# A change to a kernel

A Trainium2 kernel in raw Bass. Each change is traced through the code before it is run; then its result is given, and at the end why.

## The inputs

From the reference program:

~~~python
D_MODEL = 1024
BATCH = 1
SEQ = 256
DEPTH = 1
SC_WIDTH = D_MODEL // 4
SC_GROUPS = 4
SC_KERNEL = 3
SB_HEAD_DIM = 64
SB_HEADS = (D_MODEL // 4) // SB_HEAD_DIM
SB_WIDTH = SB_HEADS * SB_HEAD_DIM
SB_BLOCK = 128
SSM_INNER = D_MODEL // 2
SSM_HEAD_DIM = 64
SSM_HEADS = SSM_INNER // SSM_HEAD_DIM
SSM_GROUPS = 2
SSM_STATE = 64
SSM_CONV = 4
SSM_CHUNK = 256
SSM_CONV_DIM = SSM_INNER + 2 * SSM_GROUPS * SSM_STATE
N_BRANCH = 3
FFN_HIDDEN = -(-8 * D_MODEL // (3 * 256)) * 256
NORM_EPS = 1e-6
N_MOD = 6
PROJ_SIZES = (SC_WIDTH, SC_WIDTH, SC_WIDTH,
              SB_WIDTH, SB_WIDTH, SB_WIDTH,
              SSM_INNER, SSM_CONV_DIM, SSM_HEADS,
              D_MODEL, D_MODEL, D_MODEL)
IN_PROJ = sum(PROJ_SIZES)
MIX_WIDTH = D_MODEL
ATTN_WIDTH = MIX_WIDTH // 2
POOL_WIDTH = MIX_WIDTH - ATTN_WIDTH
N_HEADS = 8
HEAD_DIM = ATTN_WIDTH // N_HEADS
DILATED_BRANCHES = ((128, 1), (512, 4), (2048, 16))
MAX_SPAN = 2048
Q_BLOCK = 128
POOL_WINDOWS = (2, 4, 8, 16)
def setup_inputs(seed=0):
    out = dict(first_inputs(seed))
    for name, value in second_inputs(seed + 1).items():
        if name != "x":
            out[name + "_2"] = value
    return out
def setup_inputs(seed=0):
    import zlib
    import numpy as np
    out = dict(_drawn_inputs(seed))
    spreads = {}
    factors = {'ssm_conv_b': 8.0,
     'ssm_d': 6.394,
     'ssm_norm_w': 4.662,
     'b_ada_2': 5.412,
     'norm1_g_2': 5.341,
     'pool_scale_2': 3.599,
     'norm2_g_2': 3.697}
    for name, (base, spread) in spreads.items():
        noise = np.random.default_rng([zlib.crc32(name.encode()), seed]).standard_normal(out[name].shape)
        drawn = base * np.exp(spread * noise) if base else spread * noise
        out[name] = __import__('jax').numpy.asarray(drawn.astype(out[name].dtype))
    for name, factor in factors.items():
        out[name] = (out[name] * factor).astype(out[name].dtype)
    return out
~~~

## The kernel

This version passes the check below. Parts that the changes do not touch are left out, as marked.

~~~python
from contextlib import ExitStack
import numpy as np
import concourse.bass as bass
from concourse import mybir
ALU = mybir.AluOpType
ACT = mybir.ActivationFunctionType
F32 = mybir.dt.float32
F32R = mybir.dt.float32r
U32 = mybir.dt.uint32
X = mybir.AxisListType.X
P = 128
D = 1024
T = 256
NT = T // P
KC = D // P
# ... lines 16 to 26 left out
ORDER = [("xbc", j) for j in range(3)] + [("sc", j) for j in range(3)] + [("qk", 0), ("qk", 1), ("v", 0)]
ORDER += [("z", 0), ("z", 1)] + [("gl", j) for j in range(12)]
ORDER += [("br", j) for j in range(4)] + [("wo", j) for j in range(4)]
ORDER += [("gu", 0), ("gu", 1)]
for _i in range(1, PAIRS):
# ... lines 32 to 43 stand in the diff
MOD_READS = [8, 20, 48]
def DONE(kind, j):
    return AT[kind, j] + 1
SMALL = {}
_at = 0
# ... lines 49 to 57 left out
def build(nc, stream, mod_w, small, x, band, final_g, expert_u, expert_v, out):
    with ExitStack() as ctx:
# ... lines 60 to 68 left out
        def cut(t, at, *dims):
            n = int(np.prod(dims))
            v = t[:, at:at + n]
            if len(dims) == 2:
                return v.rearrange("p (a b) -> p a b", a=dims[0])
            if len(dims) == 3:
                return v.rearrange("p (a b c) -> p a b c", a=dims[0], b=dims[1])
            return v
# ... lines 77 to 81 left out
        areaB = sb("areaB", 9728)
        sm = sb("small", SMALL_N)
        x_sb = sb("x_sb", NT * D)[:, :].rearrange("p (t d) -> p t d", t=NT)
        xn = sb("xn", NT * D)[:, :].rearrange("p (t d) -> p t d", t=NT)
        hT = sb("hT", KC * T)[:, :].rearrange("p (k t) -> p k t", k=KC)
        mT_flat = sb("mT", KC * T)
        mT = mT_flat[:, :].rearrange("p (k t) -> p k t", k=KC)
        diag = sb("diag", D)
        gate_row = sb("gate_row", D)
# ... lines 91 to 94 left out
        stat = sb("stat", 64)
        dtb = sb("dtb", 192)
        ps = ctx.enter_context(nc.psum_tensor("ps", [P, 8, 512], F32))
        BM, BX = 2, 7
        B3 = 3
        def c_(name, a=0, b=None):
            lo, hi = SMALL[name]
# ... lines 102 to 124 left out
        sbl = cut(areaB, 0, 4, 384)
        sba = cut(areaB, 1536, 4, 384)
        decay = cut(areaB, 3072, 8, 384)
        a_rep = cut(areaB, 6144, 16, P)
        x_tok = cut(areaB, 8192, NT, 512)
        yb = cut(areaB, 9216, 2, T)
        yc = cut(areaB, 0, 4, T)
        ysq = cut(areaB, 1536, 4, T)
        prod = [cut(areaB, 3072 + 512 * n, 2, T) for n in range(6)]
# ... lines 134 to 137 left out
        w_lo = [rounded(f"w_lo{s}", "areaB", s * UNIT, UNIT) for s in range(RING)]
        hT_h, hT_l = rounded("hT_h", "mT", 0, KC, T), rounded("hT_l", "hT", 0, KC, T)
        qk2 = cut(areaA, 0, 8, T)
        v2 = cut(areaA, 2048, NT, 512)
        u2 = cut(areaA, 3072, NT, 512)
        band_sb = cut(areaA, 4096, NT, 4, T)
        pooled = cut(areaA, 6144, 4, T)
        pexp = cut(areaB, 0, 4, 384)
        pnrm = cut(areaB, 1536, 4, 384)
        pT = cut(areaB, 3072, 4, 384)
        score = cut(areaA, 0, 512)
        rest = cut(areaA, 1024, 4, P)
        cand = cut(areaA, 1536, NT, 256)
        cand_rest = cut(areaA, 2048, NT, 256)
        onehot = [cut(areaA, 512, NT * TOPK, TOPK), cut(areaA, 2560, NT * TOPK, TOPK)]
        qh = cut(areaA, 3072, 2, 512)
        y_acc = [cut(areaA, 4096, D), cut(areaA, 5120, D)]
# ... lines 155 to 171 left out
        unit_done = sem("unit_done")
        dve_step, act_step = sem("dve_step"), sem("act_step")
        c_silu = sem("c_silu")
        sq_sum, mean_sq, root = sem("sq_sum"), sem("mean_sq"), sem("root")
        xn_ready, x_T, col_ready, hT_act, hT_dve = (sem("xn_ready"), sem("x_T"), sem("col_ready"), sem("hT_act"),
                                                    sem("hT_dve"))
        evac = sem("evac")
# ... lines 179 to 191 left out
        res_done = sem("res_done")
# ... lines 193 to 196 left out
        at_s, at_max, at_exp, at_p, at_T, at_pT, at_pv, at_o = (
            sem("at_s"), sem("at_max"), sem("at_exp"), sem("at_p"), sem("at_T"), sem("at_pT"), sem("at_pv"),
            sem("at_o"))
        at_read = sem("at_read")
        pool_mm, pool_ev, pool_out, pool_y = sem("pool_mm"), sem("pool_ev"), sem("pool_out"), sem("pool_y")
# ... lines 202 to 217 left out
        class Steps:
            def __init__(self, eng, s):
                self.eng, self.s, self.n = eng, s, 0
            def __call__(self, ins):
                ins.then_inc(self.s, 1)
                self.n += 1
            def wait(self, back=0):
                self.eng.wait_ge(self.s, self.n - back)
        block = ctx.enter_context(nc.Block())
        @block.sync
        def _(sp):
            n_c = SMALL["c2"][1]
            sp.dma_start(sm[:, 0:n_c], small[:, 0:n_c]).then_inc(c_in, 16)
            sp.dma_start(x_sb, x).then_inc(x_in, 16)
# ... lines 232 to 235 left out
            def load(i, s, split):
                if split:
                    sp.wait_ge(lo_dve, RING * i + (s - RING + 1 - SPLIT0))
                    sp.wait_ge(lo_pool, RING * i + (s - RING + 1 - SPLIT0))
                else:
                    sp.wait_ge(unit_done, RING * i + (s - RING + 1))
# ... lines 242 to 256 left out
            for t in range(NT):
                sp.wait_ge(out_ready, t + 1)
                sp.dma_start(out[t * P:(t + 1) * P, :], xn[:, t, :]).then_inc(out_done, 16)
            sp.wait_ge(out_done, 16 * NT)
        @block.tensor
        def _(pe):
# ... lines 263 to 279 left out
            def gemm_T(w, bank, rhs):
                for b in range(2):
                    for k in range(KC):
                        at = (b * KC + k) * P
                        last = mm(ps[:, bank, b * T:(b + 1) * T], w[:, at:at + P], rhs[:, k, :],
                                  start=(k == 0), stop=(k == KC - 1))
                return last
            def parts(kind, j):
                u = AT[kind, j]
                pe.wait_ge(lo_dve, u - SPLIT0 + 1)
                pe.wait_ge(lo_pool, u - SPLIT0 + 1)
                return w_hi[u % RING], w_lo[u % RING]
            def mm3(o, lhs, rhs, start, stop, **kw):
                mm(o, lhs[1], rhs[0], start=start, stop=False, **kw)
                mm(o, lhs[0], rhs[1], start=False, stop=False, **kw)
                return mm(o, lhs[0], rhs[0], start=False, stop=stop, **kw)
            hT_parts = (hT_h, hT_l)
            def gemm3_T(w, bank):
                for b in range(2):
                    for k in range(KC):
                        at = (b * KC + k) * P
                        last = mm3(ps[:, bank, b * T:(b + 1) * T], [v[:, at:at + P] for v in w],
                                   [v[:, k, :] for v in hT_parts], k == 0, k == KC - 1)
                return last
            evacs = [0]
            def bank_free():
                n = evacs[0]
                evacs[0] += 1
                if n >= 2:
                    pe.wait_ge(evac, n - 1)
                return n % 2
            def proj_T(kind, j):
# ... lines 312 to 325 stand in the diff
                    pe.wait_ge(hT_lo, 4 * n)
                else:
                    pe.wait_ge(hT_act, 4 * n + 4)
            def broadcast_row(n):
                for h in range(2):
                    pe.wait_ge(diag_ready, n + 1)
                    if 2 * n + h > 0:
# ... lines 333 to 346 stand in the diff
            transposes(0)
            mod_units(*range(2, 8))
            hT_wait(0)
            for j in range(3):
                proj_T("xbc", j)
            for t in range(NT):
                for k in range(KC):
                    last = mm(ps[:, BX, 8 * t:8 * t + 8], hT[:, k, t * P:(t + 1) * P],
                              c_("w_dt", 8 * k, 8 * k + 8), start=(k == 0), stop=(k == KC - 1))
# ... lines 356 to 361 left out
            bank = bank_free()
            for t in range(NT):
                for k in range(KC):
                    last = mm(ps[:, bank, t * T:(t + 1) * T], hT[:, k, t * P:(t + 1) * P], w[:, k * T:(k + 1) * T],
                              start=(k == 0), stop=(k == KC - 1))
            last.then_inc(unit_done, 1)
            def sb_scores(h, part, stop):
                r = slice(64 * (h % 2), 64 * (h % 2) + 64)
                q, k = qk[r, h // 2, :], qk[r, 2 + h // 2, :]
                if part == 0:
                    return mm(ps[:, B3 + h, 0:T], k[:, 0:P], q[:, :], start=True, stop=stop)
                return mm(ps[:, B3 + h, T:T + P], k[:, P:T], q[:, P:T], start=True, stop=stop)
            mod_units(8, 9)
            pe.wait_ge(evac, 8)
# ... lines 376 to 382 left out
            for j in range(12):
# ... lines 384 to 411 left out
                if j == 6:
                    pe.wait_ge(acs_read, 1)
                    pe.wait_ge(sb_att, 1)
                    pe.wait_ge(evac, 9)
                    for h in range(4):
# ... lines 417 to 419 left out
                        last = mm(o[:, P:T], v1[:, 1, 64 * h:64 * h + 64], sba[:, h, T:T + P], start=False, stop=True,
                                  skip_group_check=True)
                    last.then_inc(sb_out, 1)
                    pe.wait_ge(a_ready, 2)
                    lo = SMALL["tri"][0]
                    for h in range(8):
                        o = ps[:, B3 + h // 2, (h % 2) * T:(h % 2) * T + T]
                        mm(o, a_rep[:, h, :], sm[:, lo:lo + T], start=True, stop=True)
                        last = mm(o[:, P:T], a_rep[:, 8 + h, :], c_("tri"), start=False, stop=True,
                                  skip_group_check=True)
# ... lines 430 to 438 left out
                if j == 8:
                    pe.wait_ge(w_ready, 16)
                    for h in range(8):
# ... lines 442 to 445 left out
                        last = mm(o[:, P:T], x_tok[:, 1, 64 * h:64 * h + 64], decay[:, h, T:T + P], start=False, stop=True,
                                  skip_group_check=True)
# ... lines 448 to 462 left out
            for j in range(4):
# ... lines 464 to 476 left out
                last.then_inc(unit_done, 1)
# ... lines 478 to 484 left out
            def gate_up(j, bank):
                gemm3_T(parts("gu", j), bank).then_inc(unit_done, 1)
            def down(w, first, final):
                for f in range(2):
                    for t in range(NT):
                        for n in range(2):
                            cols_f = slice(f * D + 512 * n, f * D + 512 * n + 512)
                            last = mm3(ps[:, B3 + 2 * n + t, :],
                                       [v[:, f, t * P:(t + 1) * P] for v in (hid_h, hid_l)],
                                       [v[:, cols_f] for v in w], first and f == 0, final and f == 1,
                                       skip_group_check=True)
                last.then_inc(unit_done, 1)
# ... lines 497 to 505 left out
            with pe.Fori(2, PAIRS) as i:
                def parts_of(n):
                    u0 = AT["gu", 4] + n
                    pe.wait_ge(lo_dve, 3 * i + (u0 - SPLIT0 + 1 - 6))
                    pe.wait_ge(lo_pool, 3 * i + (u0 - SPLIT0 + 1 - 6))
# ... lines 511 to 513 left out
                gemm3_T(w, 0).then_inc(unit_done, 1)
                for n in range(2):
                    pe.wait_ge(mod_summed, 2 * i + (25 + n))
                    mod_sum_over_partitions(n, [ps[:, BM, bass.ds(4 * i + (48 + 2 * n + b), 1)] for b in range(2)])
                w = parts_of(1)
                pe.wait_ge(hid_ready, 2 * i)
                down(w, False, False)
                gemm3_T(parts_of(2), 1).then_inc(unit_done, 1)
# ... lines 522 to 528 stand in the diff
            evacs[0] = 24
            for j in range(4):
                w = parts("qk2", j)
# ... lines 532 to 538 stand in the diff
                        for k in range(4):
                            kk = 4 * j + k
# ... lines 541 to 548 stand in the diff
                    h = 4 * b + n
                    r = slice(64 * (h % 2), 64 * (h % 2) + 64)
                    q, k = qk2[r, h // 2, :], qk2[r, 4 + h // 2, :]
                    mm(ps[:, B3 + n, 0:P], q[:, 0:P], k[:, 0:P], start=True, stop=True)
                    last = mm(ps[:, B3 + n, P:384], q[:, P:T], k[:, :], start=True, stop=True)
                last.then_inc(at_s, 1)
            flat = ps[:, :, :].rearrange("p b n -> p (b n)")
# ... lines 556 to 563 stand in the diff
                        last = nc.tensor.transpose(flat[:, at:at + P], pnrm[:, n, P * m:P * m + P], c_("ident"))
                last.then_inc(at_T, 1)
            def att_values(b):
                pe.wait_ge(at_pT, b + 1)
                if b:
                    pe.wait_ge(at_o, b)
                else:
                    pe.wait_ge(row_ready, 6)
                for n in range(4):
                    h = 4 * b + n
                    r = slice(64 * (h % 2), 64 * (h % 2) + 64)
                    o = ps[r, BX, (n // 2) * T:(n // 2) * T + T]
                    mm(o, v2[:, 0, 64 * h:64 * h + 64], pT[:, n, 0:T], start=True, stop=True)
                    last = mm(o[:, P:T], v2[:, 1, 64 * h:64 * h + 64], pT[:, n, T:384], start=False, stop=True,
# ... lines 578 to 583 stand in the diff
                mm(o, u2[:, 0, g * P:(g + 1) * P], band_sb[:, 0, g, :], start=True, stop=True)
# ... lines 585 to 606 stand in the diff
            hT_wait(3)
            def sub_scores(h):
                pe.wait_ge(evac, 31 + h + 1)
                if h >= 4:
                    pe.wait_ge(s_ready, h - 3)
                for t in range(NT):
                    for p in range(2):
                        last = mm(ps[:, B3 + h % 4, (2 * t + p) * P:(2 * t + p + 1) * P],
# ... lines 615 to 617 left out
            for h in range(HEADS):
                w = arrived("wq", h)
                if h >= 2:
                    pe.wait_ge(evac, 31 + h - 1)
                gemm_T(w, h % 2, hT).then_inc(unit_done, 1)
                if h:
                    sub_scores(h - 1)
                else:
                    broadcast_row(5)
            sub_scores(HEADS - 1)
        @block.scalar
        def _(act):
            step = Steps(act, act_step)
            A = nc.scalar.activation
# ... lines 632 to 638 stand in the diff
                  ACT.Sqrt).then_inc(root, 1)
            def hT_part(n):
                for k in (0, 1, 4, 5):
                    act.wait_ge(x_T, KC // 2 * n + k // 2 + 1)
                    src = ps[:, B3 + k // 2, (k % 2) * T:(k % 2) * T + T]
                    if n < 3:
                        act.wait_ge(col_ready, (1, 3, 4)[n])
                        scale, bias = (cols[:, c + k:c + k + 1] for c in (16 * n, 16 * n + 8))
                        A(hT[:, k, :], src, ACT.Identity, scale=scale, bias=bias).then_inc(hT_act, 1)
                        if n in (1, 2):
                            A(hT_h[:, k, :], src, ACT.Identity, scale=scale, bias=bias).then_inc(hTh_act, 1)
                    else:
                        A(hT[:, k, :], src, ACT.Identity).then_inc(hT_act, 1)
            def copy_out(kind, j, dst, func=ACT.Identity, scale=1.0, bank=0, w=512):
                act.wait_ge(unit_done, DONE(kind, j))
                src = ps[:, bank, :].rearrange("p (b t) -> p b t", b=2)
                A(dst, src, func, scale=scale).then_inc(evac, 1)
            def split_hi(u, i=0):
                act.wait_ge(w_in[u % RING], i * 16 + 16 * (u // RING + 1))
                if u >= SPLIT0 + RING:
                    act.wait_ge(unit_done, i * RING + (u - RING + 1))
                A(w_hi[u % RING], slot[u % RING], ACT.Identity).then_inc(hi_ready, 1)
            def row_copy(n, dst):
                for h in range(2):
                    act.wait_ge(row_mm, 2 * n + h + 1)
                    A(dst[:, 512 * h:512 * h + 512], ps[:, BX, :], ACT.Identity).then_inc(row_ready, 1)
            act.wait_ge(c_in, 16)
            A(cols[:, 48:64], c_("c", 0, 16), ACT.Silu).then_inc(c_silu, 1)
            act.wait_ge(small_in, 16)
            A(dtb[:, 32:40], c_("a_log"), ACT.Exp).then_inc(a_exp, 1)
# ... lines 669 to 680 left out
            A(dtb[:, 64:80], dtb[:, 48:64], ACT.Exp, scale=-1.0).then_inc(dt_exp, 1)
            act.wait_ge(dt_one, 1)
            A(dtb[:, 96:112], dtb[:, 80:96], ACT.Ln).then_inc(dt_log, 1)
# ... lines 684 to 691 left out
            step.wait()
            step(A(sbl, sbl, ACT.Exp, scale=-1.0))
            step.wait()
            A(sbl, sbl, ACT.Ln, bias=1.0).then_inc(sb_log, 1)
            for b in range(6):
                act.wait_ge(conv_done, b + 1)
                A(xbc[:, b, :], xbc[:, b, :], ACT.Silu, bias=c_("ssm_b", b, b + 1)).then_inc(xbc_ready, 1)
# ... lines 699 to 701 left out
            for j in range(12):
                copy_out("gl", j, gates[:, 2 * j:2 * j + 2, :], func=ACT.Sigmoid, bank=n % 2)
                n += 1
                if j == 4:
                    act.wait_ge(sb_arg, 1)
                    A(sba, sba, ACT.Exp).then_inc(sb_att, 1)
                    for t in range(NT):
                        act.wait_ge(xs_T, t + 1)
                        A(x_tok[:, t, :], ps[:, BX, :], ACT.Identity).then_inc(x_tok_ready, 1)
                if j == 6:
                    act.wait_ge(sb_out, 1)
                    A(yb, ps[:, BX, :].rearrange("p (b t) -> p b t", b=2), ACT.Identity).then_inc(sb_y, 1)
                if j == 6:
                    for hh in range(2):
                        act.wait_ge(dec_arg, 8 * hh + 8)
                        A(decay[:, 4 * hh:4 * hh + 4, :], decay[:, 4 * hh:4 * hh + 4, :], ACT.Exp)\
                            .then_inc(dec_exp, 1)
                if j == 9:
                    act.wait_ge(yms, 1)
                    A(ysq[:, 0:2, :], ysq[:, 0:2, :], ACT.Sqrt).then_inc(yroot, 1)
            row_copy(0, gate_row)
            act.wait_ge(merged, 4)
            split_hi(SPLIT0)
            split_hi(SPLIT0 + 1)
            act.wait_ge(unit_done, DONE("wo", 3))
# ... lines 727 to 734 stand in the diff
            for f in range(2):
                act.wait_ge(unit_done, DONE("gu", f))
                A(sg[:, f, :], ps[:, f, 0:T], ACT.Silu).then_inc(silu_done, 1)
                split_hi(SPLIT0 + 3 + f)
            with act.Fori(1, PAIRS) as i:
                for f in range(2):
                    act.wait_ge(unit_done, 3 * i + (AT["gu", 2 + f] - 3 + 1))
                    act.wait_ge(hid_ready, 2 * i + (f - 1))
                    A(sg[:, f, :], ps[:, f, 0:T], ACT.Silu).then_inc(silu_done, 1)
                    if f == 0:
                        split_hi(SPLIT0 + 5 - 3, i)
                        split_hi(SPLIT0 + 6 - 3, i)
                    else:
                        split_hi(SPLIT0 + 7 - 3, i)
            row_copy(1, gate_row)
            act.wait_ge(unit_done, DONE("dn", PAIRS - 1))
# ... lines 751 to 758 stand in the diff
            for j in range(4):
# ... lines 760 to 769 stand in the diff
                    for t, (lo, hi) in enumerate(((0, P), (P, 384))):
                        A(pnrm[:, n, lo:hi], pexp[:, n, lo:hi], ACT.Exp, scale=0.125,
                          bias=stat[:, 4 * t + n:4 * t + n + 1]).then_inc(at_exp, 1)
            def pT_copy(b):
                act.wait_ge(at_T, b + 1)
                if b:
                    act.wait_ge(at_pv, b)
                A(pT, flat_ps[:, 0:1536].rearrange("p (a b) -> p a b", a=4), ACT.Identity).then_inc(at_pT, 1)
            def o_copy(b):
                act.wait_ge(at_pv, b + 1)
# ... lines 780 to 803 stand in the diff
                act.wait_ge(top_v, h + 1)
                A(gate_h, gate_h, ACT.Exp).then_inc(top_exp, 1)
            def gelu(h):
                act.wait_ge(row_used, ROWS * (2 * NT * h + NT + 1))
                A(now, now, ACT.Gelu).then_inc(gelu_done, 1)
            for h in range(HEADS + 1):
                if h < HEADS:
                    act.wait_ge(unit_done, DONE("wq", h))
                    if h >= 2:
                        act.wait_ge(s_mm, h - 1)
                    A(qh[:, h % 2, :], ps[:, h % 2, :], ACT.Identity).then_inc(evac, 1)
                if h == 0:
                    row_copy(5, gate_row)
                else:
# ... lines 818 to 820 left out
                    A(score, ps[:, B3 + (h - 1) % 4, :], ACT.Identity).then_inc(s_ready, 1)
                if h == 1:
                    gate_exp(0)
                if h == 2:
                    gelu(0)
                if h >= 3:
                    gate_exp(h - 2)
# ... lines 828 to 835 stand in the diff
            for m in range(MOD_EARLY):
                pool.dma_start(mod_place(m), mod_w[m]).then_inc(mod_arrived(m)[0], 16)
            def load_mods(m0, m1):
                with pool.Fori(m0 // 2, m1 // 2) as i:
# ... lines 840 to 851 left out
            def split_lo(u, i=0):
                s = u % RING
                pool.wait_ge(hi_ready, i * RING + (u - SPLIT0 + 1))
# ... lines 855 to 905 left out
        def _(dve):
            V = nc.vector
            step = Steps(dve, dve_step)
            def rstd(n, pieces):
                need = {0: 2, 1: 6, 2: 8, 3: 12, 4: 14, 5: 16, 6: 18}[n]
                dve.wait_ge(sq_sum, need)
                src = stat[:, 8 * (n % 4):8 * (n % 4) + 2]
                if pieces == 2:
                    step(V.tensor_tensor(stat[:, 8 * (n % 4) + 4:8 * (n % 4) + 6], src,
                                         stat[:, 8 * (n % 4) + 2:8 * (n % 4) + 4], ALU.add))
                    step.wait()
                    src = stat[:, 8 * (n % 4) + 4:8 * (n % 4) + 6]
# ... lines 918 to 922 left out
                step.wait()
                return r
            def normalise(n, r):
                for t in range(NT):
                    V.tensor_scalar(xn[:, t, :], x_sb[:, t, :], r[:, t:t + 1], None, ALU.mult).then_inc(xn_ready, 1)
            def hT_part(n):
                if n < 3:
                    dve.wait_ge(col_ready, (1, 3, 4)[n])
                for k in (2, 3, 6, 7):
                    dve.wait_ge(x_T, KC // 2 * n + k // 2 + 1)
                    src = ps[:, B3 + k // 2, (k % 2) * T:(k % 2) * T + T]
                    if n < 3:
                        scale, bias = (cols[:, c + k:c + k + 1] for c in (16 * n, 16 * n + 8))
                        ins = V.tensor_scalar(hT[:, k, :], src, scale, bias, ALU.mult, ALU.add)
                        if n in (1, 2):
                            step(ins)
                            step(V.tensor_scalar(hT_h[:, k, :], src, scale, bias, ALU.mult, ALU.add))
                            step.wait()
                            ins = V.tensor_tensor(hT_l[:, k, :], hT[:, k, :], hT_h[:, k, :].bitcast(F32),
                                                  ALU.subtract)
                        ins.then_inc(hT_dve, 1)
                    else:
                        V.tensor_copy(hT[:, k, :], src).then_inc(hT_dve, 1)
            def mod_products(places, vec, wait_for):
                o = [mod_sum[:, n * T:(n + 1) * T] for n in range(2)]
                for k in range(KC):
                    for n in range(2):
                        w = places[n].rearrange("p (k c) -> p k c", k=KC)[:, k, :]
                        if k == 0:
                            ins = V.tensor_scalar(o[n], w, vec[:, k:k + 1], None, ALU.mult)
                        else:
                            wait_for(1 if k < KC - 1 or n == 0 else 0)
                            ins = V.scalar_tensor_tensor(out=o[n], in0=w, scalar=vec[:, k:k + 1], in1=o[n],
# ... lines 956 to 958 left out
                        else:
                            ins.then_inc(mod_summed, 1)
            def split_lo(u, i=0):
                s = u % RING
                dve.wait_ge(hi_ready, i * RING + (u - SPLIT0 + 1))
                V.tensor_tensor(w_lo[s][:, 0:HALF], slot[s][:, 0:HALF], w_hi[s][:, 0:HALF].bitcast(F32),
                                ALU.subtract).then_inc(lo_dve, 1)
            def mod_units(m0, m1):
                for m in range(m0, m1, 2):
# ... lines 968 to 974 left out
                    for ins in mod_products([mod_place(m), mod_place(m + 1)], vec, step.wait):
                        step(ins)
            def modulation(m0, m1):
                dve.wait_ge(mod_used, m1)
                V.tensor_tensor(modT[:, 2 * m0:2 * m1], ps[:, BM, 2 * m0:2 * m1], c_("mod_b", 2 * m0, 2 * m1),
                                ALU.add).then_inc(mod_read, 1)
# ... lines 981 to 983 left out
            def spread(n, vec):
                if n:
                    dve.wait_ge(row_mm, 2 * n)
                V.tensor_tensor(diag3, ident8, vec.unsqueeze(2).to_broadcast([P, 8, P]), ALU.mult)\
# ... lines 988 to 1008 stand in the diff
            normalise(0, rstd(0, 1))
            mod_units(2, 8)
            modulation(0, 8)
            step(V.scalar_tensor_tensor(out=cols[:, 0:8], in0=modT[:, 8:16], scalar=1.0, in1=c_("g_pre_mix"),
                                        op0=ALU.add, op1=ALU.mult))
            step.wait()
# ... lines 1015 to 1017 left out
            for k in range(4):
                for b in range(6):
                    w = c_("ssm_w", 4 * b + k, 4 * b + k + 1)
                    if k == 0:
                        if b % 2 == 0:
                            dve.wait_ge(evac, b // 2 + 1)
                        step(V.tensor_scalar(xbc[:, b, :], xbc_raw[:, b, 0:T], w, None, ALU.mult))
                    else:
                        step.wait(5)
                        ins = V.scalar_tensor_tensor(out=xbc[:, b, :], in0=xbc_raw[:, b, k:k + T], scalar=w,
                                                     in1=xbc[:, b, :], op0=ALU.mult, op1=ALU.add)
                        if k < 3:
                            step(ins)
                        else:
                            ins.then_inc(conv_done, 1)
                if k == 2:
                    step.wait()
# ... lines 1035 to 1040 left out
            step.wait()
# ... lines 1042 to 1045 left out
            V.tensor_scalar(u, e, 1.0, None, ALU.add).then_inc(dt_one, 1)
# ... lines 1047 to 1050 left out
            step.wait()
# ... lines 1052 to 1056 left out
            step.wait()
            step(V.tensor_tensor(dt, lin, dtb[:, 160:176], ALU.add))
            step.wait()
# ... lines 1060 to 1066 left out
            dve.wait_ge(evac, 6)
            step(V.tensor_tensor(cx[:, :, 2:], sc[:, 2:4, :], sc[:, 4:6, :], ALU.mult))
            step.wait()
            for k in range(3):
                for b in range(2):
# ... lines 1072 to 1074 left out
                    else:
                        step.wait(1)
                        step(V.scalar_tensor_tensor(out=ya[:, b, :], in0=cx[:, b, k:k + T], scalar=w,
                                                    in1=ya[:, b, :], op0=ALU.mult, op1=ALU.add))
            step.wait()
# ... lines 1080 to 1086 left out
            step.wait()
# ... lines 1088 to 1098 left out
            for h in range(8):
                col = ps[:, B3 + h // 2, (h % 2) * T:(h % 2) * T + T]
                V.scalar_tensor_tensor(out=decay[:, h, 0:T], in0=col, scalar=dtb[:, 176 + h:177 + h],
                                       in1=c_("ssm_bias", 0, T), op0=ALU.subtract, op1=ALU.add).then_inc(dec_arg, 1)
# ... lines 1103 to 1119 left out
            step.wait()
            step(V.tensor_tensor(yc, yc, zg, ALU.mult))
            step.wait()
# ... lines 1123 to 1125 left out
            V.tensor_scalar(ysq[:, 0:2, :], ps[:, BX, :].rearrange("p (b t) -> p b t", b=2), 1.0 / (2 * P), EPS, ALU.mult,
                            ALU.add).then_inc(yms, 1)
            dve.wait_ge(yroot, 1)
            step(V.reciprocal(ysq[:, 0:2, :], ysq[:, 0:2, :]))
            step.wait()
            for b in range(4):
                ins = V.scalar_tensor_tensor(out=yc[:, b, :], in0=yc[:, b, :], scalar=c_("ssm_norm", b, b + 1),
                                             in1=ysq[:, b // 2, :], op0=ALU.mult, op1=ALU.mult)
                if b < 3:
                    step(ins)
            step.wait()
            ins.then_inc(yc_ready, 1)
            modulation(8, 20)
            step(V.tensor_tensor(modT[:, 16:24], modT[:, 16:24], c_("g_post_mix"), ALU.mult))
            step.wait()
            spread(0, modT[:, 16:24])
            step(V.scalar_tensor_tensor(out=cols[:, 16:24], in0=modT[:, 32:40], scalar=1.0, in1=c_("g_pre_ffn"),
                                        op0=ALU.add, op1=ALU.mult))
            V.tensor_copy(cols[:, 24:32], modT[:, 24:32]).then_inc(col_ready, 2)
            for j in range(4):
                dve.wait_ge(unit_done, DONE("br", j))
                if j == 0:
                    dve.wait_ge(evac, 23)
# ... lines 1149 to 1153 left out
                step.wait()
                step(V.tensor_tensor(pr[0], pr[0], pr[1], ALU.add))
                step.wait()
                V.tensor_tensor(mT[:, 2 * j:2 * j + 2, :], pr[0], pr[2], ALU.add).then_inc(merged, 1)
            mod_units(20, 24)
# ... lines 1159 to 1165 stand in the diff
                dve.wait_ge(silu_done, i * 2 + (f + 1))
                up = ps[:, f, T:2 * T]
                V.tensor_tensor(hid[:, f, :], sg[:, f, :], up, ALU.mult).then_inc(hid_step, 1)
                V.tensor_tensor(hid_h[:, f, :], sg[:, f, :], up, ALU.mult).then_inc(hid_step, 1)
# ... lines 1170 to 1172 left out
            split_lo(SPLIT0 + 2)
# ... lines 1174 to 1176 left out
            split_lo(SPLIT0 + 3)
            split_lo(SPLIT0 + 4)
            mod_units(26, 28)
            with dve.Fori(1, PAIRS) as i:
                split_lo(SPLIT0 + 5 - 3, i)
                dve.wait_ge(unit_done, 3 * i + (AT["dn", 0] - 3 + 1))
# ... lines 1183 to 1187 left out
                for ins in mod_products([mod_place(26), mod_place(27)], cols[:, 56:64],
                                        lambda n: dve.wait_ge(mod_step, 14 * i + (own[0] - n - 14))):
                    ins.then_inc(mod_step, 1)
                    own[0] += 1
                hidden(1, i)
                split_lo(SPLIT0 + 6 - 3, i)
                split_lo(SPLIT0 + 7 - 3, i)
            modulation(20, 48)
            step(V.tensor_tensor(modT[:, 40:48], modT[:, 40:48], c_("g_post_ffn"), ALU.mult))
            step(V.scalar_tensor_tensor(out=cols[:, 32:40], in0=modT[:, 56:64], scalar=1.0, in1=c_("norm1"),
                                        op0=ALU.add, op1=ALU.mult))
            step.wait()
# ... lines 1200 to 1206 stand in the diff
            for u in range(AT["qk2", 2], SPLIT0 + SPLITS):
                split_lo(u)
            V.scalar_tensor_tensor(out=modT[:, 80:88], in0=modT[:, 80:88], scalar=1.0, in1=c_("norm2"),
                                   op0=ALU.add, op1=ALU.mult).then_inc(col_ready, 2)
            for b in range(2):
# ... lines 1212 to 1214 left out
                for n in range(4):
                    slope = 2.0 ** (-(4 * b + n + 1))
                    ins = V.scalar_tensor_tensor(out=pexp[:, n, :], in0=c_("dist"), scalar=-8.0 * slope,
                                                 in1=ps[:, B3 + n, 0:384], op0=ALU.mult, op1=ALU.add)
                    if n < 3:
                        step(ins)
                ins.then_inc(at_read, 1)
                step.wait()
                dve.wait_ge(at_read, b + 1)
                mx = stat[:, 0:8]
                step(V.tensor_reduce(stat[:, 8:12], pexp[:, :, 0:P], X, ALU.max))
                step(V.tensor_reduce(stat[:, 12:16], pexp[:, :, P:384], X, ALU.max))
                step.wait()
                V.tensor_scalar(mx, stat[:, 8:16], -0.125, None, ALU.mult).then_inc(at_max, 1)
# ... lines 1229 to 1231 left out
                step(V.tensor_tensor(pnrm, pnrm, c_("count").unsqueeze(1).to_broadcast([P, 4, 384]), ALU.mult))
                step.wait()
                for t, (lo, hi) in enumerate(((0, P), (P, 384))):
                    step(V.tensor_reduce(stat[:, 16 + 4 * t:20 + 4 * t], pnrm[:, :, lo:hi], X, ALU.add))
                step.wait()
                step(V.reciprocal(stat[:, 16:24], stat[:, 16:24]))
                step.wait()
                for t, (lo, hi) in enumerate(((0, P), (P, 384))):
                    ins = V.tensor_tensor(pnrm[:, :, lo:hi], pnrm[:, :, lo:hi],
                                          stat[:, 16 + 4 * t:20 + 4 * t].unsqueeze(2).to_broadcast([P, 4, hi - lo]),
                                          ALU.mult)
                    if t == 0:
                        step(ins)
                step.wait()
                ins.then_inc(at_p, 1)
# ... lines 1247 to 1255 stand in the diff
            for t in range(NT):
                step(V.scalar_tensor_tensor(out=xn[:, t, :], in0=x_sb[:, t, :], scalar=r[:, t:t + 1],
                                            in1=scale_row[:, :], op0=ALU.mult, op1=ALU.mult))
            step.wait()
            for t in range(NT):
                V.tensor_tensor(xn[:, t, :], xn[:, t, :], shift_row[:, :], ALU.add).then_inc(xn_ready, 1)
            hT_part(3)
            n_step = [0]
            def own(ins):
                ins.then_inc(route_step, 1)
# ... lines 1266 to 1302 left out
            def route_pairs(h):
# ... lines 1304 to 1325 left out
                V.scalar_tensor_tensor(out=idx[:, bass.ds(NT * TOPK * h, NT * TOPK)], in0=pick[0], scalar=float(P),
                                       in1=pick[1], op0=ALU.mult, op1=ALU.add).then_inc(idx_ready, 1)
# ... lines 1328 to 1339 left out
            def weights(h):
                z = stat[:, 0:NT]
                dve.wait_ge(top_exp, h + 1)
                V.tensor_reduce(z, gate_h, X, ALU.add).then_inc(weigh_step, 1)
# ... lines 1344 to 1352 left out
            def weighted_sums(h, next_head=None):
                for t in range(NT):
                    if t and next_head is not None:
                        route_pairs(next_head)
                    for r in range(ROWS):
                        dve.wait_ge(row_in[r], h * (16 * 2 * NT) + 16 * (NT + t + 1))
                        dve.wait_ge(row_used, h * (2 * NT * ROWS) + (ROWS * (NT + t + 1) + r - 1))
                        y = (y_acc, y_alt)[r % 2][t]
                        V.scalar_tensor_tensor(out=y, in0=row[r], scalar=weight[:, t, r:r + 1], in1=y,
                                               op0=ALU.mult, op1=ALU.add).then_inc(row_used, 1)
                dve.wait_ge(row_used, h * (2 * NT * ROWS) + ROWS * (2 * NT + 1))
            for y in y_acc + y_alt:
                step(V.memset(y, 0.0))
            step.wait()
# ... lines 1367 to 1380 left out
            for t in range(NT):
                step(V.tensor_tensor(y_acc[t], y_acc[t], y_alt[t], ALU.add))
            step.wait()
            for t in range(NT):
# ... lines 1385 to 1398 stand in the diff
def _cols(v):
    return np.asarray(v).reshape(-1, P).T
def _t_units(w):
    w = w.reshape(KC, P, -1, 2, P).transpose(2, 1, 3, 0, 4)
# ... lines 1403 to 1406 left out
def _pair_blocks(w):
    k = w.shape[0] // P
    return w.reshape(k, P, KC // 2, 2, P).transpose(2, 1, 3, 0, 4).reshape(KC // 2, P, -1)
def _mod_units(w):
    return w.reshape(KC, P, -1, T).transpose(2, 1, 0, 3).reshape(-1, P, UNIT)
def _constants():
    p, c = np.arange(P)[:, None], np.arange(P)[None, :]
    key, wide = np.arange(P)[:, None], np.arange(T)[None, :]
    strict = np.concatenate([key < wide, key < np.arange(P)[None, :]], 1)
    loose = np.concatenate([key <= wide, key <= np.arange(P)[None, :]], 1)
    dist = np.concatenate([p - c, P + p - wide], 1)
# ... lines 1418 to 1493 left out
~~~

## The check

Each version is built for the chip and then run in the instruction-level simulator with its race detector on. The run must end, and the outputs must be finite and agree with the reference within bounds. A version can fail by a data race, a semaphore race, a deadlock, NaN or inf, wrong values, a read of memory that it has not written, or a refusal by the build. The simulator fills memory that was never written with NaN and refuses most reads of bytes that still belong to an earlier tile. The race detector takes semaphore waits and drains, with what follows from them, as order. Queue order serves between TensorE's matmuls and transposes, except in the row-tile case below; on another engine it does not order a compute instruction's write after an earlier compute instruction's read, whatever the distance. It also counts as data races, when nothing orders them, two engines on one PSUM bank and 32-partition quadrant, reads included; two matmuls from different row tiles of one tiling mode into one bank and quadrant; and two Pool instructions in which different Q7 cores both read or both write the same 16 partitions, the cores being counted from each operand's start partition. A wait on an engine's compute instruction covers its earlier compute instructions. Most reads of SBUF or PSUM bytes last written under another tensor's name are refused, padding included.

## Change 1, to the kernel above

~~~diff
--- before.py
+++ after.py
@@ -32,12 +32,12 @@
     ORDER += [("gu", 2 * _i), ("dn", _i - 1), ("gu", 2 * _i + 1)]
 ORDER += [("dn", PAIRS - 1)]
 ORDER += [("qk2", j) for j in range(4)] + [("v2", 0), ("v2", 1), ("u2", 0), ("u2", 1)]
-ORDER += [("wo2", j) for j in range(4)] + [("wq", j) for j in range(8)]
+ORDER += [("wo2", j) for j in (1, 3, 0, 2)] + [("wq", j) for j in range(8)]
 AT = {name: n for n, name in enumerate(ORDER)}
 UNITS = len(ORDER)
 ROUTE_STEPS = 5 * 4 + 1 + 5 * NT + 5 * 2
 SPLIT0 = AT["gu", 0]
-SPLITS = AT["wo2", 0] - SPLIT0
+SPLITS = AT["wo2", 1] - SPLIT0
 HALF = UNIT // 2
 MOD_EARLY = 8
 MODS = 48
@@ -312,14 +312,13 @@
                 w = arrived(kind, j)
                 gemm_T(w, bank_free(), hT).then_inc(unit_done, 1)
             def transposes(n):
-                for k in range(KC):
-                    for t in range(NT):
-                        if k == 0:
-                            pe.wait_ge(xn_ready, NT * n + t + 1)
+                for t in range(NT):
+                    pe.wait_ge(xn_ready, NT * n + t + 1)
+                    for k in range(KC):
                         last = nc.tensor.transpose(ps[:, B3 + k // 2, (k % 2) * T + t * P:(k % 2) * T + (t + 1) * P],
                                                    xn[:, t, k * P:(k + 1) * P], c_("ident"))
-                    if k % 2:
-                        last.then_inc(x_T, 1)
+                        if t == NT - 1 and k % 2:
+                            last.then_inc(x_T, 1)
             def hT_wait(n):
                 pe.wait_ge(hT_dve, 4 * n + 4)
                 if n in (1, 2):
@@ -333,14 +332,15 @@
                         pe.wait_ge(row_ready, 2 * n + h)
                     mm(ps[:, BX, :], c_("ones"), diag[:, 512 * h:512 * h + 512], start=True, stop=True)\
                         .then_inc(row_mm, 1)
-            def wide(kind, j, lhs, n_from_0=None):
+            def wide(kind, j, lhs, late_first=False):
                 w = arrived(kind, j)
                 bank = B3 + 2 * (j // 2)
                 for t in range(NT):
                     for k in range(4):
                         kk = 4 * (j % 2) + k
                         last = mm(ps[:, bank + t, :], lhs[:, kk, t * P:(t + 1) * P], w[:, 512 * k:512 * k + 512],
-                                  start=(kk == 0), stop=(kk == KC - 1))
+                                  start=(kk == (4 if late_first else 0)), stop=(kk == (3 if late_first else KC - 1)),
+                                  skip_group_check=late_first)
                 last.then_inc(unit_done, 1)
             pe.wait_ge(small_in, 16)
             mod_units(0, 1)
@@ -522,7 +522,7 @@
             pe.wait_ge(hid_ready, FB)
             down(parts("dn", PAIRS - 1), False, True)
             mod_units(46, 47)
-            pe.wait_ge(res_done, 1)
+            pe.wait_ge(res_done, 2)
             broadcast_row(1)
             transposes(2)
             hT_wait(2)
@@ -532,7 +532,7 @@
                 if j >= 2:
                     pe.wait_ge(evac, 23 + j - 1)
                 gemm3_T(w, j % 2).then_inc(unit_done, 1)
-            for kind, bank in (("v2", B3), ("u2", B3 + 2)):
+            def token_major(kind, bank):
                 for j in range(2):
                     w = parts(kind, j)
                     for t in range(NT):
@@ -541,8 +541,9 @@
                             last = mm3(ps[:, bank + t, :], [v[:, kk, t * P:(t + 1) * P] for v in hT_parts],
                                        [v[:, 512 * k:512 * k + 512] for v in w], kk == 0, kk == KC - 1)
                     last.then_inc(unit_done, 1)
+            token_major("v2", B3)
             def att_scores(b):
-                pe.wait_ge(evac, 31)
+                pe.wait_ge(evac, 29)
                 if b:
                     pe.wait_ge(at_read, b)
                 for n in range(4):
@@ -556,8 +557,10 @@
             def att_transposes(b):
                 pe.wait_ge(at_p, b + 1)
                 if b == 0:
-                    pe.wait_ge(pool_ev, 1)
+                    pe.wait_ge(evac, 31)
                     pe.wait_ge(mod_read, 3)
+                else:
+                    pe.wait_ge(pool_y, 1)
                 for n in range(4):
                     for m in range(3):
                         at = 384 * n + P * m
@@ -578,6 +581,12 @@
                               skip_group_check=True)
                 last.then_inc(at_pv, 1)
             att_scores(0)
+            pe.wait_ge(res_done, 4)
+            broadcast_row(2)
+            token_major("u2", 0)
+            att_transposes(0)
+            att_scores(1)
+            att_values(0)
             pe.wait_ge(band_in, 16)
             for g in range(4):
                 o = ps[:, g // 2, (g % 2) * T:(g % 2) * T + T]
@@ -585,22 +594,20 @@
                 last = mm(o[:, P:T], u2[:, 1, g * P:(g + 1) * P], band_sb[:, 1, g, P:T], start=False, stop=True,
                           skip_group_check=True)
             last.then_inc(pool_mm, 1)
-            pe.wait_ge(res_done, 2)
-            broadcast_row(2)
-            att_transposes(0)
-            att_scores(1)
-            att_values(0)
-            att_transposes(1)
-            att_values(1)
-            pe.wait_ge(at_pT, 2)
+            pe.wait_ge(pool_ev, 1)
             for g in range(4):
                 last = mm(ps[:, g // 2, (g % 2) * T:(g % 2) * T + T], c_("pool_w", g * P, (g + 1) * P),
                           pooled[:, g, :], start=True, stop=True)
             last.then_inc(pool_out, 1)
+            att_transposes(1)
+            pe.wait_ge(pool_y, 1)
+            pe.wait_ge(at_read, 2)
+            for j in (1, 3):
+                wide("wo2", j, mT, True)
+            att_values(1)
             pe.wait_ge(at_o, 2)
-            pe.wait_ge(pool_y, 1)
-            for j in range(4):
-                wide("wo2", j, mT)
+            for j in (0, 2):
+                wide("wo2", j, mT, True)
             for n in (3, 4):
                 broadcast_row(n)
             transposes(3)
@@ -632,7 +639,11 @@
             def squares(n, source, outs):
                 for m, (s, o) in enumerate(zip(source, outs)):
                     A(o, s, ACT.Square, accum_out=stat[:, 8 * (n % 4) + m:8 * (n % 4) + m + 1]).then_inc(sq_sum, 1)
-            sq_n = [0]
+            def residual_squares(n, m):
+                for t in range(NT):
+                    act.wait_ge(res_done, NT * (n - 1) + t + 1)
+                    A(xn[:, t, :], x_sb[:, t, :], ACT.Square, accum_out=stat[:, 8 * (m % 4) + t:8 * (m % 4) + t + 1])\
+                        .then_inc(sq_sum, 1)
             def square_root(n, w):
                 act.wait_ge(mean_sq, n + 1)
                 A(stat[:, 32 + 2 * (n % 8):32 + 2 * (n % 8) + w], stat[:, 48 + 2 * (n % 8):48 + 2 * (n % 8) + w],
@@ -727,8 +738,7 @@
             squares(1, [ps[:, B3 + b, :] for b in range(4)],
                     [xn[:, b % 2, 512 * (b // 2):512 * (b // 2) + 512] for b in range(4)])
             square_root(1, 2)
-            act.wait_ge(res_done, 1)
-            squares(2, [x_sb[:, t, :] for t in range(NT)], [xn[:, t, :] for t in range(NT)])
+            residual_squares(1, 2)
             square_root(2, 2)
             hT_part(1)
             split_hi(SPLIT0 + 2)
@@ -751,8 +761,7 @@
             squares(3, [ps[:, B3 + b, :] for b in range(4)],
                     [xn[:, b % 2, 512 * (b // 2):512 * (b // 2) + 512] for b in range(4)])
             square_root(3, 2)
-            act.wait_ge(res_done, 2)
-            squares(4, [x_sb[:, t, :] for t in range(NT)], [xn[:, t, :] for t in range(NT)])
+            residual_squares(2, 4)
             square_root(4, 2)
             split_hi(AT["qk2", 2])
             hT_part(2)
@@ -760,10 +769,11 @@
                 copy_out("qk2", j, qk2[:, 2 * j:2 * j + 2, :], bank=j % 2)
                 split_hi(AT["qk2", 3] + j)
             split_hi(AT["u2", 1])
-            for kind, dst, bank in (("v2", v2, B3), ("u2", u2, B3 + 2)):
+            def token_major(kind, dst, bank):
                 act.wait_ge(unit_done, DONE(kind, 1))
                 for t in range(NT):
                     A(dst[:, t, :], ps[:, bank + t, :], ACT.Identity).then_inc(evac, 1)
+            token_major("v2", v2, B3)
             def att_exp(b):
                 act.wait_ge(at_max, b + 1)
                 for n in range(4):
@@ -780,24 +790,24 @@
                 A(mT[:, 2 * b:2 * b + 2, :], ps[:, BX, :].rearrange("p (b t) -> p b t", b=2), ACT.Identity)\
                     .then_inc(at_o, 1)
             flat_ps = ps[:, :, :].rearrange("p b n -> p (b n)")
-            act.wait_ge(pool_mm, 1)
-            A(pooled, flat_ps[:, 0:1024].rearrange("p (a b) -> p a b", a=4), ACT.Identity).then_inc(pool_ev, 1)
             row_copy(2, gate_row)
             att_exp(0)
+            token_major("u2", u2, 0)
             pT_copy(0)
             att_exp(1)
             o_copy(0)
-            pT_copy(1)
-            o_copy(1)
+            act.wait_ge(pool_mm, 1)
+            A(pooled, flat_ps[:, 0:1024].rearrange("p (a b) -> p a b", a=4), ACT.Identity).then_inc(pool_ev, 1)
             act.wait_ge(pool_out, 1)
             for g in range(4):
                 A(mT[:, 4 + g, :], flat_ps[:, g * T:(g + 1) * T], ACT.Identity,
                   scale=c_("pool_scale", g, g + 1)).then_inc(act_step if g < 3 else pool_y, 1)
             step.n += 3
+            pT_copy(1)
+            o_copy(1)
             row_copy(3, scale_row)
             row_copy(4, shift_row)
-            act.wait_ge(res_done, 3)
-            squares(5, [x_sb[:, t, :] for t in range(NT)], [xn[:, t, :] for t in range(NT)])
+            residual_squares(3, 5)
             square_root(5, 2)
             hT_part(3)
             def gate_exp(h):
@@ -828,8 +838,7 @@
                     gelu(h - 2)
             gate_exp(HEADS - 1)
             gelu(HEADS - 1)
-            act.wait_ge(res_done, 4)
-            squares(6, [x_sb[:, t, :] for t in range(NT)], [xn[:, t, :] for t in range(NT)])
+            residual_squares(4, 6)
             square_root(6, 2)
         @block.gpsimd
         def _(pool):
@@ -988,21 +997,17 @@
                     .then_inc(diag_ready, 1)
             def residual(n, r, rows):
                 dve.wait_ge(row_ready, rows)
-                for b in range(4):
-                    t, lo = b % 2, 512 * (b // 2)
-                    src = ps[:, B3 + b, :]
-                    if r is None:
-                        step(V.tensor_tensor(xn[:, t, lo:lo + 512], src, gate_row[:, lo:lo + 512], ALU.mult))
-                    else:
-                        step(V.scalar_tensor_tensor(out=xn[:, t, lo:lo + 512], in0=src, scalar=r[:, t:t + 1],
-                                                    in1=gate_row[:, lo:lo + 512], op0=ALU.mult, op1=ALU.mult))
-                step.wait()
                 for t in range(NT):
-                    ins = V.tensor_tensor(x_sb[:, t, :], x_sb[:, t, :], xn[:, t, :], ALU.add)
-                    if t == 0:
-                        step(ins)
-                step.wait()
-                ins.then_inc(res_done, 1)
+                    for b in (t, NT + t):
+                        lo = 512 * (b // 2)
+                        src = ps[:, B3 + b, :]
+                        if r is None:
+                            step(V.tensor_tensor(xn[:, t, lo:lo + 512], src, gate_row[:, lo:lo + 512], ALU.mult))
+                        else:
+                            step(V.scalar_tensor_tensor(out=xn[:, t, lo:lo + 512], in0=src, scalar=r[:, t:t + 1],
+                                                        in1=gate_row[:, lo:lo + 512], op0=ALU.mult, op1=ALU.mult))
+                    step.wait()
+                    V.tensor_tensor(x_sb[:, t, :], x_sb[:, t, :], xn[:, t, :], ALU.add).then_inc(res_done, 1)
             step(V.memset(xbc_raw[:, :, 0:3], 0.0))
             step(V.memset(cx[:, :, 0:2], 0.0))
             mod_units(0, 2)
@@ -1159,7 +1164,7 @@
             split_lo(SPLIT0)
             split_lo(SPLIT0 + 1)
             residual(0, rstd(1, 2), 2)
-            dve.wait_ge(res_done, 1)
+            dve.wait_ge(res_done, 2)
             normalise(1, rstd(2, 1))
             hT_part(1)
             def hidden(f, i=0):
@@ -1200,7 +1205,7 @@
             V.tensor_copy(cols[:, 40:48], modT[:, 48:56]).then_inc(col_ready, 1)
             spread(1, modT[:, 40:48])
             residual(1, rstd(3, 2), 4)
-            dve.wait_ge(res_done, 2)
+            dve.wait_ge(res_done, 4)
             normalise(2, rstd(4, 1))
             spread(2, modT[:, 64:72])
             hT_part(2)
@@ -1247,9 +1252,9 @@
             dve.wait_ge(col_ready, 6)
             spread(3, modT[:, 80:88])
             spread(4, modT[:, 72:80])
-            dve.wait_ge(unit_done, DONE("wo2", 3))
+            dve.wait_ge(unit_done, DONE("wo2", 2))
             residual(2, None, 6)
-            dve.wait_ge(res_done, 3)
+            dve.wait_ge(res_done, 6)
             spread(5, modT[:, 88:96])
             r = rstd(5, 1)
             dve.wait_ge(row_ready, 10)
@@ -1385,14 +1390,10 @@
                 step(V.tensor_tensor(y_acc[t], y_acc[t], gate_row[:, :], ALU.mult))
             step.wait()
             for t in range(NT):
-                ins = V.tensor_tensor(x_sb[:, t, :], x_sb[:, t, :], y_acc[t], ALU.add)
-                if t == 0:
-                    step(ins)
-            step.wait()
-            ins.then_inc(res_done, 1)
+                V.tensor_tensor(x_sb[:, t, :], x_sb[:, t, :], y_acc[t], ALU.add).then_inc(res_done, 1)
             r = rstd(6, 1)
             dve.wait_ge(final_in, 16)
-            dve.wait_ge(res_done, 4)
+            dve.wait_ge(res_done, 8)
             for t in range(NT):
                 V.scalar_tensor_tensor(out=xn[:, t, :], in0=x_sb[:, t, :], scalar=r[:, t:t + 1], in1=final_row,
                                        op0=ALU.mult, op1=ALU.mult).then_inc(out_ready, 1)
~~~

### Trace

1. Hunks in order.
 - ORDER places `wo2` as 1, 3, 0, 2; SPLITS now ends at `AT["wo2", 1]`.
 - `transposes` loops over t outside k; xn_ready, x_T, banks 3-6.
 - `wide` gains `late_first`: start at kk 4, stop at kk 3.
 - PE's res_done waits double.
 - `token_major` becomes a function; u2 moves from banks 5, 6 to 0, 1 and after att_scores(0), whose wait falls from evac 31 to 29.
 - att_transposes waits evac 31 (b=0) or pool_y (b=1). Pool and wo2 work is reordered.
 - ACT: `residual_squares` per t on res_done; u2 copies moved after att_exp(0); pool copies moved before pT_copy(1).
 - DVE: `residual` per t, with two res_done increments; waits 2, 4, 6, 8; final adds likewise.

2. Numbering. ORDER has 9 units, then 14 (23), then br and wo (31), then gu 0 and 1 at 31 and 32. FFN_HIDDEN is 11*256 = 2816, and a gu unit yields 128 hidden columns, so there are 22 of them and PAIRS is 11. The loop adds 30 and the last dn one, so qk2 starts at 64, v2 is 68 and 69, u2 is 70 and 71, and wo2 starts at 72 with j=1. SPLITS ends at 72 as before. The last wo2 is j=2, which is what `DONE("wo2", 2)` waits for.

3. RING. The ACT Fori makes three `split_hi` calls per trip, `split_lo` waits `hi_ready, i * RING + ...`, and PE waits `lo_dve, 3 * i + ...`. So RING is 3. UNIT is 2048 by `_mod_units` (KC*T). Slots: 69 is slot 0, 70 is slot 1, 71 is slot 2.

4. `wide`: j=1 fills banks 3, 4 with kk 4..7, start at 4; j=3 does banks 5, 6; j=0 and j=2 add kk 0..3 and stop at 3. The Trainium skill's PSUM page says a matmul without `first_mm` adds where the bit is set, which the first half leaves it. att_values(1) in between writes bank 7 only. mT 4..7 is ready by `pool_y`, mT 0..3 by `at_o, 2`. Sound.

5. `transposes`: can the t=0 pass write banks 4-6 too soon, now that it needs only the first xn_ready? normalise(1) and normalise(2) follow the residual's bank reads on DVE and follow rstd's sq_sum wait, which covers the ACT squares. x_T rises four times, each after both t parts of its bank. Closed.

6. `residual`: for t=0, banks 3 and 5 go to xn[:,0], `step.wait()`, then the add increments res_done. ACT overwrites xn[:,0] only at res_done 1, after the add that read it. DVE meanwhile uses xn[:,1]. Totals are 2, 4, 6, 8, and residual_squares(4, 6) waits 7 and 8. sq_sum still rises by two per call. Closed.

7. evac: 23 before qk2, 27 after it, 29 after v2, 31 after u2. att_scores(0) at 29 finds banks 3, 4 read out, and banks 5, 6 were read by hT_part before hT_wait(2). The u2 matmuls in banks 0, 1 come after qk2's copies (27). att_transposes(0) waits 31 before writing banks 0-2. Bank use is closed.

8. Deadlock: ACT runs token_major v2, row_copy(2), att_exp(0), u2 copies, pT_copy(0). PE runs att_scores(0), broadcast_row(2), u2, att_transposes(0). Row copy needs row_mm 5 and 6; the second broadcast needs row_ready 5. att_exp(0) needs at_max 1 from DVE, which starts from the scores. `split_hi(AT["u2", 1])` precedes all this and needs unit_done 69, that is units through 68 (v2, 0), which runs without ACT's later work. No cycle shows. Later, the pool copies precede pT_copy(1), and PE issues pool_out before att_transposes(1), which waits pool_y. That order agrees.

9. SBUF under the moved u2. `parts("u2", j)` returns `w_lo[u % RING]`, and `w_lo = [rounded(f"w_lo{s}", "areaB", s * UNIT, UNIT) ...]`. So u2,0 reads areaB 2048..4095 and u2,1 reads 4096..6143. The attention buffers share areaB: `pexp = cut(areaB, 0, 4, 384)` is 0..1535, `pnrm = cut(areaB, 1536, 4, 384)` is 1536..3071, `pT` is 3072..4607. Does attention write any of these before u2's matmuls have read them?

10. pexp lies in slot 0, last used by unit 69 (v2,1). att_scores(0) follows evac 29, so DVE's pexp writes come after that read. Closed.

11. pT: written by pT_copy(0) after at_T 1, which PE reaches after evac 31, so after both u2 units. Closed.

12. pnrm: row n=1 spans 1920..2303, n=2 spans 2304..2687, n=3 spans 2688..3071. Columns 2048..3071 are w_lo1's elements 0..1023, the k=0 and k=1 blocks of u2,0, which `mm3` reads as `lhs[0] , rhs[1]` with w's low part at both t=0 and t=1. The writer is ACT: `A(pnrm[:, n, lo:hi], pexp[...], ACT.Exp, ...)` in att_exp(0), behind `act.wait_ge(at_max, b + 1)`.

13. Which order covers that pair? at_max 1 follows at_s 1, raised by att_scores(0), which now stands before u2 on PE. row_copy(2) ahead of att_exp(0) follows row_mm 6, and that matmul also precedes u2 on PE. ACT's own wait for `DONE("u2", 1)` sits in token_major("u2", u2, 0), after att_exp(0). No printed wait makes ACT see u2,0 finish before pnrm is written. Formerly `u2` stood ahead of att_scores(0) on PE, and ACT's wait for `DONE("u2", 1)` stood ahead of att_exp(0), which supplied exactly this order. DVE lines 1212-1214 and 1229-1231 are not shown; the latter follow the at_max increment.

14. Can the reverse order save it? Were ACT first, PE would read softmax numerators instead of low weight parts, and bytes written under areaB's name. In time, PE goes into 24 matmuls of 512 columns for u2,0, while DVE takes four 384-wide operations and two reductions before at_max, so the accesses plausibly overlap. Either way they are unordered write and read. hT_h in mT is safe, since o_copy(0) follows att_values(0), after u2.

15. Forecast: counts, banks and progress hold, but ACT's att_exp(0) write to pnrm and PE's u2,0 read of w_lo1 share 1024 columns of areaB with nothing between them. The expected report is a data race. Wrong values or a stale-name read are the lesser alternatives on one particular timing.

Verdict before the run: it fails with a data race (chance of passing: 6 in 100).

### Result

The version failed with a data race.

~~~text
RaceCondition: Single-core race (core 0)
WRITE(areaB) without proper synchronization with prior op READ(w_lo1_55) which is PE instruction #2299, but this WRITE is only synchronized with PE instructions through #2285.
Prior Instruction I-1721 :  PE Matmult out=[dt.float32@ps_set+512:[[4096, 128], [1, 512]]] in=[dt.float32r@w_lo1_55_set:[[2048, 128], [1, 512]], dt.float32r@hT_h_57_set+128:[[2048, 128], [1, 128]]] start_tensor_calc=False stop_tensor_calc=False tile_size=(128, 128) tile_position=(0, 0) 
Current Instruction I-2356 : ACT Activation out=[dt.float32@areaB_set+2048:[[9728, 128], [1, 256]]] in=[dt.float32@areaB_set+512:[[9728, 128], [1, 256]], dt.float32@stat_set+5:[[64, 128], [1, 1]], 0.125, 0] func=ActivationFunctionType.Exp  update:S[at_exp]++1
~~~

## Trying a fix

Steps 12 and 13 found it: ACT's write at areaB+2048, 256 wide, is `pnrm` row n=1, t=1; the prior reader is `u2`,0 on `w_lo1_55`, PE #2299, past the synchronized #2285. ACT must wait for that unit; waiting there keeps the new order.

~~~diff
--- before.py
+++ after.py
@@ -792,4 +792,5 @@
             flat_ps = ps[:, :, :].rearrange("p b n -> p (b n)")
             row_copy(2, gate_row)
+            act.wait_ge(unit_done, DONE("u2", 0))
             att_exp(0)
             token_major("u2", u2, 0)
~~~

The count 71 follows every `u2`,0 matmul, so `pnrm` is written after `w_lo1` is read; `u2`,1 starts at 4096, beyond `pnrm`. PE needs only `row_copy(2)` and the earlier splits from ACT to reach that count, so no cycle shows. DVE's work on `pnrm` likely follows `at_exp`. No count or space changes. The remaining risk is a second fault in the reordered tail, where left-out lines hide some waits. Chance of passing: 86 in 100.

The patched version passed the check.

The pass shows that the added wait orders the pair and brings no deadlock; it was not run on a chip. It cures the fault and gives up `att_exp(0)`'s overlap with `u2`,0, though row 0 and the first part of row 1 end at 2047, before `w_lo1`; the wait could stand after those. The try's "only" is wrong: `att_scores(0)` also needs ACT's `v2` copies, which ACT issues before `row_copy(2)`, so they close no cycle. "Likely follows `at_exp`" guesses at left-out DVE lines.

## Why change 1 failed

The check takes only waits and drains, with what follows from them, as order between engines. Before the change `u2` came first, and `pe.wait_ge(evac, 31)` held `att_scores(0)`, so everything started by the scores came after it. The Trainium skill's architecture page calls unsynchronised access to the same memory a real hazard, so a chip could multiply softmax terms as weights (not run).

The trace in hindsight. The forecast was right. Steps 12 and 13 decided it: step 12 overlaid `pnrm` on `w_lo1`, and step 13 found no ACT wait covering `u2`,0. Step 13 named DVE lines left out; the report settles that nothing in them orders this write after the read. The lesser alternatives that step 15 named are settled by the reported race. The pass of the patched version supports the closures in steps 4 to 8, 10 and 11 under the check.

To carry over. When instructions move behind work of another phase, list the buffers that alias their operands, split weight parts included, and check that each later write to the same bytes is ordered after the moved reads, by waits or drains and what follows from them.
